# A change to a kernel

A Trainium2 kernel in raw Bass. Each change is traced through the code before it is run; then its result is given, and at the end why.

## The inputs

From the reference program:

~~~python
D_MODEL = 1024
BATCH = 1
SEQ = 128
DEPTH = 1
DEC_BATCH = 1
DEC_SEQ = 512
PAST_LEN = 128
GRID_W = 64
CHUNK = 128
GMLP_WIDTH = 1024
GMLP_GROUPS = 8
GMLP_GROUP_DIM = GMLP_WIDTH // GMLP_GROUPS
SSD_INNER = 2 * D_MODEL
SSD_HEADDIM = 64
SSD_HEADS = SSD_INNER // SSD_HEADDIM
SSD_GROUPS = 4
SSD_HPG = SSD_HEADS // SSD_GROUPS
SSD_STATE = 128
SSD_CONV = 5
SSD_CONV_CH = SSD_INNER + 2 * SSD_GROUPS * SSD_STATE
N_EXPERTS = 16
N_EXPERT_GROUPS = 4
EXPERTS_PER_GROUP = N_EXPERTS // N_EXPERT_GROUPS
TOP_K = 2
D_EXPERT = 512
N_MOD = 6
EPS = 1e-6
IN_PROJ_DIM = 2 * D_MODEL + 2 * GMLP_WIDTH + SSD_INNER + SSD_CONV_CH + 2 * SSD_HEADS
IN_SPLITS = (
    D_MODEL,
    2 * D_MODEL,
    2 * D_MODEL + GMLP_WIDTH,
    2 * D_MODEL + 2 * GMLP_WIDTH,
    2 * D_MODEL + 2 * GMLP_WIDTH + SSD_INNER,
    2 * D_MODEL + 2 * GMLP_WIDTH + SSD_INNER + SSD_CONV_CH,
    2 * D_MODEL + 2 * GMLP_WIDTH + SSD_INNER + SSD_CONV_CH + SSD_HEADS,
)
~~~

The reference program's inputs, by name, type and shape:

~~~text
x_prompt: float32 [1, 128, 1024]
x_sample: float32 [1, 512, 1024]
state_ssd: float32 [1, 1, 2, 32, 64, 128]
c: float32 [1, 1024]
c_ctx: float32 [1024]
w_mod: float32 [1, 1024, 6144]
b_mod: float32 [1, 6144]
norm1_w: float32 [1, 1024]
w_in: float32 [1, 1024, 9280]
gmlp_norm_w: float32 [1, 1024]
gmlp_ws: float32 [1, 8, 128, 128]
gmlp_bs: float32 [1, 8, 128]
conv_w: float32 [1, 5, 3072]
conv_b: float32 [1, 3072]
dt_bias: float32 [1, 2, 32]
a_log: float32 [1, 2, 32]
d_skip: float32 [1, 32]
ssd_norm_w: float32 [1, 2048]
w_branch_a: float32 [1, 1024, 1024]
w_branch_b: float32 [1, 2048, 1024]
w_out: float32 [1, 1024, 1024]
norm2_w: float32 [1, 1024]
router_w: float32 [1024, 16]
router_bias: float32 [16]
w_gate_e: float32 [1, 16, 1024, 512]
w_up_e: float32 [1, 16, 1024, 512]
w_down_e: float32 [1, 16, 512, 1024]
final_norm_w: float32 [1024]
~~~

## The kernel

This version passes the check below. Parts that the changes do not touch are left out, as marked.

~~~python
import concourse.bass as bass
from concourse import mybir
from contextlib import ExitStack
F32 = mybir.dt.float32
F32R = mybir.dt.float32r
BF16 = mybir.dt.bfloat16
I32 = mybir.dt.int32
U32 = mybir.dt.uint32
ALU = mybir.AluOpType
ACT = mybir.ActivationFunctionType
AX = mybir.AxisListType
P = 128
D = 1024
KD = D // P
# ... lines 15 to 22 left out
GW = HPG * HD
INNER = G * GW
KI = INNER // P
NE = 16
# ... lines 27 to 32 left out
NMB = 26
BIG = 1.0e30
O_H = 0
O_X = 10240
O_BC = 20480
O_TMP = 28160
O_MG = 33280
O_RAW = 38400
# ... lines 41 to 43 left out
REGIONS = (O_H, O_X, O_BC, O_TMP, O_MG, O_RAW, O_HL, O_K)
KOFF = dict(ident=0, le=128, ge=256, gt=384, lt=512, one=640, e128=768, pri16=784, pri4=800, thr=804, col=812, sel=840, end=842)
class Kit:
# ... lines 47 to 51 left out
        self.ps = ctx.enter_context(nc.psum_tensor("banks", [P, 8, 512], F32))
    def sem(self, name):
        self.sems.append(self.nc.alloc_semaphore(name=name))
        return self.sems[-1]
# ... lines 56 to 64 left out
    def at(self, off, *dims):
        n = 1
        for d in dims:
            n *= d
        first = max(o for o in REGIONS if o <= off)
        end = min(o for o in REGIONS + (ARENA,) if o >= off + n)
        t = self.placed(f"words_{first}_{end}", first, end - first, F32)
        return self.shaped(t[:, off - first:off - first + n], dims)
# ... lines 73 to 83 left out
    def const(self, name, n=P):
        return self.at(O_K, KOFF["end"])[:, KOFF[name]:KOFF[name] + n]
class Chain:
    def __init__(self, eng, sem):
        self.eng, self.sem, self.n = eng, sem, 0
# ... lines 89 to 93 left out
class Weights:
    def __init__(self, kit, stream, units):
        self.nc, self.units, self.count, self.first = kit.nc, units, units.shape[0], 0
        self.raw = kit.at(O_RAW, 2, UNIT)
# ... lines 98 to 106 left out
class Section(Weights):
    AHEAD = 2
    def __init__(self, stream, n):
        self.nc, self.units, self.count = stream.nc, stream.units, stream.count
# ... lines 111 to 118 left out
    def load(self, sp, i):
# ... lines 120 to 122 left out
        sp.dma_start(self.raw[:, i % 2, :], self.units[i]).then_inc(self.raw_loaded[i % 2], 16)
# ... lines 124 to 150 left out
        last = nc.tensor.matmul(out, lhs[1](k), rhs[0](k), start=False, stop=(k == nk - 1))
# ... lines 152 to 154 left out
        last = split3(nc, out(h), [lambda k, x=x: x[:, k, t * P:(t + 1) * P] for x in w],
                      [lambda k, x=x: x[:, k, h * HALF:(h + 1) * HALF] for x in moving], nk)
    return last
def token_part(nc, w, c, half, stationary, out):
    for k in range(4):
        kk = 4 * half + k
        rows = [x[:, kk, c * P:(c + 1) * P] for x in stationary]
        nc.tensor.matmul(out, rows[0], w[0][:, k, :], start=(kk == 0), stop=False)
        nc.tensor.matmul(out, rows[0], w[1][:, k, :], start=False, stop=False)
        last = nc.tensor.matmul(out, rows[1], w[0][:, k, :], start=False, stop=(kk == KD - 1))
# ... lines 165 to 169 left out
def stage_gmlp(kit, stream, io, scr):
    nc, ps = kit.nc, kit.ps
    WM = [kit.at(o, 4096) for o in (O_H, O_H + 5120, O_MG, O_BC + 2304)]
    RB = (4, 5, 7, 3)
    x = kit.at(O_X, NC, D)
    pos = kit.at(O_X + 5120, NC - 1, D)
    xn = kit.at(O_X + 5120, NC, D)
    cond = kit.at(O_TMP, 16)
    sc = kit.at(O_TMP + 16, KD, 32)
    row = kit.at(O_TMP + 272, 2048)
    bcol = kit.at(O_TMP + 2320, 2, KD)
    n1 = kit.at(O_TMP + 4128, KD)
    AS = kit.at(O_TMP + 4136, 2, KD, 2)
    xssq = kit.at(O_TMP + 4168, NC)
    xrr = kit.at(O_TMP + 4173, NC)
    xsq = kit.at(O_BC, D)
    xfull = kit.at(O_BC + 1024, 2, T)
    ht = hi, lo = kit.rnd(O_H, KD, T), kit.rnd(O_H + 5120, KD, T)
    ident, sel = kit.const("ident"), kit.const("sel", 2)
# ... lines 189 to 193 left out
    V = kit.at(O_X, NC, D)
    ya = kit.at(O_X + 5120, KD, T)
    ya_hi, ya_lo = kit.rnd(O_X + 5120, KD, T), kit.rnd(O_X + 10240, KD, T)
    full = kit.at(O_TMP, 2, T)
    wsT = kit.at(O_TMP + 1280, KD, P)
    bsb = kit.at(O_TMP + 2304, KD, P)
    nw = kit.at(O_TMP + 3328, KD)
    ssq = kit.at(O_TMP + 3336, NC)
    rr = kit.at(O_TMP + 3341, NC)
    sq = kit.at(O_TMP + 3400, D)
# ... lines 204 to 214 left out
    with nc.Block() as block:
        @block.sync
        def _(sp):
# ... lines 218 to 223 left out
            for j in range(4):
                sp.dma_start(WM[j], io["w_mod"][j]).then_inc(s_w[j], 16)
# ... lines 226 to 228 left out
            sp.dma_start(scr["xp"].rearrange("(c p) d -> p c d", p=P), x).then_inc(s_xp, 16)
# ... lines 230 to 233 left out
            sp.dma_start(bsb, io["gmlp_bs"].partition_broadcast(P)).then_inc(s_c, 16)
# ... lines 235 to 237 left out
        def _(pool):
            zero = kit.at(O_TMP + 4600, 512)
# ... lines 240 to 242 left out
            rows = [(scr["xs"], b) for b in range(NMB + 1)] + [(scr["ys"], b) for b in range(NE, NMB)]
            for dst, b in rows:
                pool.dma_start(dst[b * P:(b + 1) * P, :].rearrange("p (a d) -> p a d", a=2),
                               zero.unsqueeze(1).broadcast_to([P, 2, 512])).then_inc(s_zo, 16)
            pool.wait_ge(s_zo, 16 * len(rows))
        @block.tensor
        def _(pe):
            def add_parts(j):
                pe.wait_ge(s_part, j + 1)
                for q in range(4 * j, 4 * j + 4):
                    last = nc.tensor.matmul(ps[:, 6, 2 * q:2 * q + 2], row[:, q * P:(q + 1) * P], sel, start=True, stop=True)
                return last
            pe.wait_ge(s_k, 16)
            pe.wait_ge(s_act, 1)
            for j in range(4):
                pe.wait_ge(s_w[j], 16)
                for k in range(KD):
                    g = k % 4
                    last = nc.tensor.matmul(ps[32 * g:32 * g + 32, RB[j], :], sc[:, k, :], WM[j][:, k * 512:(k + 1) * 512],
                                            start=(k < 4), stop=(k >= 4))
                last.then_inc(s_row, 1)
                if j:
                    add_parts(j - 1)
            add_parts(3).then_inc(s_sum, 1)
# ... lines 267 to 276 left out
            def first_tile(k):
# ... lines 278 to 282 left out
                for c in range(NC):
                    rows = [v[:, k, c * P:(c + 1) * P] for v in ht]
                    o = ps[:, 3 + c, :]
                    nc.tensor.matmul(o, rows[0], whi, start=(k == 0), stop=False)
                    nc.tensor.matmul(o, rows[0], wlo, start=False, stop=False)
                    last = nc.tensor.matmul(o, rows[1], whi, start=False, stop=(k == KD - 1))
# ... lines 289 to 298 left out
            for i in range(2, 4):
                w.ready(pe, i)
                n, half = divmod(i, 2)
                for c in range(NC):
                    if n and half == 0 and c >= 3:
                        pe.wait_ge(s_vev, c - 2)
                    last = token_part(nc, w.parts(i, 4), c, half, ht, ps[:, (3 + NC * n + c) % 8, :])
                    if half and c < NC - 1:
# ... lines 307 to 340 left out
        def _(act):
            act.wait_ge(s_small, 48)
            act.wait_ge(s_pad, 1)
            nc.scalar.activation(sc[:, :, 0:2], cond.rearrange("p (k s) -> p k s", s=2), ACT.Silu).then_inc(s_act, 1)
# ... lines 345 to 359 left out
            for k in range(KD):
# ... lines 361 to 365 left out
                for st, src, cols in ((0, first, slice(0, P)), (1, rest, slice(P, T))):
# ... lines 367 to 409 left out
        def _(dve):
            ch = Chain(dve, s_dve)
            nc.vector.memset(sc, 0.0).then_inc(s_pad, 1)
# ... lines 413 to 417 left out
            ch.step(nc.vector.tensor_scalar(xssq, xssq, 1.0 / D, EPS, ALU.mult, ALU.add))
# ... lines 419 to 446 left out
            nc.vector.tensor_scalar(ssq, ssq, 1.0 / D, EPS, ALU.mult, ALU.add).then_inc(s_n, 1)
# ... lines 448 to 504 left out
def stage_conv(kit, stream, io):
    nc, ps = kit.nc, kit.ps
    nt = (INNER + 2 * G * P) // P
    n, W0 = nt // 2, 2 + T + 4
    pre, acc, post = kit.at(O_TMP, 2, W0), kit.at(O_TMP + 2 * W0, 2, W0 - 4), kit.at(O_TMP + 4 * W0 - 8, 2, T)
    cw, cb = kit.at(O_TMP + 4 * W0 + 1280, nt, TAPS), kit.at(O_TMP + 4 * W0 + 1400, nt)
# ... lines 511 to 513 left out
    ident = kit.const("ident")
# ... lines 515 to 524 left out
    DT, A = kit.at(O_TMP + 4480, NC, 64), kit.at(O_TMP + 4800, NC, 64)
    d_in, d_hl, d_pe, d_act, d_dve = (kit.sem("d_" + x) for x in ("in", "split", "pe", "act", "dve"))
    DT_STEPS = 16
    with nc.Block() as block:
        @block.sync
        def _(sp):
            sp.dma_start(raw, io["w_dt"]).then_inc(d_in, 16)
            sp.dma_start(bias, io["dt_bias"]).then_inc(d_in, 16)
            sp.dma_start(alog, io["a_log"].partition_broadcast(P)).then_inc(d_in, 16)
# ... lines 534 to 538 left out
        def _(pe):
# ... lines 540 to 561 left out
            for i in range(n):
                w.ready(pe, i)
                for t in range(2):
                    if i:
                        pe.wait_ge(s_pre, 3 * (2 * i + t - 1))
                    elif t:
# ... lines 568 to 621 left out
        def _(dve):
# ... lines 623 to 636 left out
            for odd in range(15, 1, -2):
                ch.sync()
                ch.step(nc.vector.scalar_tensor_tensor(out=q, in0=q, scalar=1.0 / odd, in1=s2, op0=ALU.add, op1=ALU.mult))
# ... lines 640 to 669 left out
def stage_gates(kit, stream, scr):
    nc, ps = kit.nc, kit.ps
    zs = kit.at(O_TMP, NC, 512)
    gs = kit.at(O_TMP + NC * 512, 2, T)
# ... lines 674 to 679 left out
    with nc.Block() as block:
# ... lines 681 to 685 left out
        def _(pe):
            for i in range(nz):
                w.ready(pe, i)
                n, half = divmod(i, 2)
                for c in range(NC):
                    m = NC * n + c
                    if half == 0 and m >= 8:
                        pe.wait_ge(s_silu, m - 7)
                    last = token_part(nc, w.parts(i, 4), c, half, ht, ps[:, (1 + m) % 8, :])
                    if half and c < NC - 1:
# ... lines 696 to 731 left out
        def _(pool):
            for n in range(nz // 2):
                for c in range(NC):
                    pool.wait_ge(s_silu, NC * n + c + 1)
                    pool.dma_start(scr["z"][c * P:(c + 1) * P, n * 512:(n + 1) * 512], zs[:, c, :]).then_inc(s_out[c], 16)
            for i in range(ng):
                for t in range(2):
                    pool.wait_ge(s_sig, 2 * i + t + 1)
                    pool.dma_start(scr["gb"][2 * i + t], gs[:, t, :]).then_inc(s_gout[t], 16)
            for c in range(NC):
                pool.wait_ge(s_out[c], 8 * nz)
            for t in range(2):
                pool.wait_ge(s_gout[t], 16 * ng)
def stage_ssd(kit, io, scr, out):
    nc, ps = kit.nc, kit.ps
    hF, hB0 = kit.at(O_H, 4, INNER), kit.at(O_H + 4 * INNER, INNER)
    hB1 = kit.at(O_HL, INNER)
    SLOTS = 4
    E = kit.at(O_HL + 2048, SLOTS, 1024)
    XT = kit.at(O_HL + 6144, 6, 256)
    SO = kit.at(O_TMP + 1792, 2, 512)
    CS = kit.at(O_HL + 5120, T)[0:64]
    XD = kit.at(O_K + 848, 2, 512)
    NCS = kit.at(O_TMP + 3360, 2, NC, 32)
    EX = kit.at(O_TMP, 6, NC, 32)
    DD = kit.at(O_TMP + 960, 2, NC, 32)
    CB = kit.at(O_TMP + 1280, 2, 2, P)
    OF = kit.at(O_TMP + 1792, 2, 2, 256)
    YK = kit.at(O_TMP + 2816, 2, 256)
# ... lines 761 to 769 stand in the diff
    BT, CT = kit.at(O_BC, G, T), kit.at(O_BC + 2560, G, T)
    sums = [(kit.const(m), d) for m, d in (("le", 0), ("gt", 0), ("one", 0), ("ge", 1), ("lt", 1), ("one", 1))]
    le, ge = kit.const("le"), kit.const("ge")
    names = ("states_loaded", "sums_done", "exps_done", "scales_done", "sums_turned", "sums_taken", "sums_stored", "gaps_done", "decays_done", "rows_timed",
             "cb_done", "cb_masked", "matrix_ready", "off_done", "off_scaled", "y_done", "skip_ready", "y_steps", "rest_ready", "state_product",
             "state_carried", "context_state")
    (states_loaded, sums_done, exps_done, scales_done, sums_turned, sums_taken, sums_stored, gaps_done, decays_done, rows_timed,
     cb_done, cb_masked, matrix_ready, off_done, off_scaled, y_done, skip_ready, y_steps, rest_ready, state_product,
     state_carried, context_state) = (kit.sem("s_" + x) for x in names)
    state_stored = [kit.sem(f"s_state_stored{j}") for j in range(2)]
    sums_spread = [kit.sem(f"s_sums_spread{k}") for k in range(4)]
    y_whole = kit.sem("y_whole")
# ... lines 782 to 788 stand in the diff
    ctx_states = [(d, 0, g) for d in range(2) for g in range(G)]
    fwd = [(0, c, g) for c in (1, 2, 3) for g in range(G)]
    bwd = [(1, c, g) for c in (4, 3, 2) for g in range(G)]
    states = ctx_states + fwd + bwd
    NX, NF = len(ctx_states), len(ctx_states) + len(fwd)
    bank_of = lambda x: 7 if x >= NF or x % 2 else 6
    hb = lambda c: (hB0, hB1)[(4 - c) % 2]
    x_at = {j: [] for j in range(NS)}
    for x in range(NX, NF):
        x_at[(x - NX) * 2 // 3].append(x)
    for x, (d, c, g) in enumerate(bwd):
        x_at[subs.index((c, g, 0))].append(NF + x)
    cols = lambda g: slice(g * GW, (g + 1) * GW)
    heads4 = lambda g, q: slice(g * HPG + 4 * q, g * HPG + 4 * q + 4)
    byhead = lambda v, n: v.rearrange("p (h n) -> p h n", h=n)
    def weigh(eng, ops, x):
        d, c, g = states[x]
        if x >= 2:
            eng.wait_ge(state_product, x - 1)
        ops.tensor_tensor(byhead(XD[:, x % 2, :], HPG), byhead(X[:, c, cols(g)], HPG),
                          DD[:, d, c, g * HPG:(g + 1) * HPG].unsqueeze(2).broadcast_to([P, HPG, HD]),
                          ALU.mult).then_inc(rows_weighed[x % 2], 1)
    NP = 4 * D // P
    early = {3: 0, 7: 1}
    EARLY = len(early)
    at_sub = {}
    for i in range(NP - EARLY):
        at_sub[i * NS // (NP - EARLY)] = EARLY + i
    with nc.Block() as block:
        @block.sync
# ... lines 819 to 828 stand in the diff
                if j >= SLOTS:
                    sp.wait_ge(y_done, j - SLOTS + 1)
                sp.dma_start(E[:, j % SLOTS, :], scr["sums"][:, n:n + 1024].partition_broadcast(P)).then_inc(sums_spread[j % SLOTS], 16)
            sp.dma_start(cond, io["cond"]).then_inc(cond_loaded, 16)
# ... lines 833 to 839 stand in the diff
            sp.wait_ge(sums_stored, 16 * 16)
            for j in range(SLOTS):
                spread(j)
            for x, (d, c, g) in enumerate(ctx_states):
# ... lines 844 to 869 stand in the diff
                c, g, q = subs[j]
                if j >= 3:
                    pool.wait_ge(y_done, j - 2)
                hs = heads4(g, q).start
                rows = byhead(X[:, c, g * GW + q * 256:g * GW + (q + 1) * 256], 4)
                dt = DT[:, c, :].rearrange("p (d h) -> p d h", d=2)[:, :, hs:hs + 4]
                nc.gpsimd.tensor_tensor(XT[:, 2 * (j % 3):2 * (j % 3) + 2, :].rearrange("p d (h n) -> p d h n", h=4),
                                        rows.unsqueeze(1).broadcast_to([P, 2, 4, HD]),
                                        dt.unsqueeze(3).broadcast_to([P, 2, 4, HD]), ALU.mult).then_inc(rows_timed, 1)
            def finish_y(j):
                c, g, q = subs[j]
                pool.wait_ge(off_scaled, j - N0 + 1)
                pool.wait_ge(skip_ready, j + 1)
                nc.gpsimd.tensor_tensor(OF[:, j % 2, 1, :], YK[:, j % 2, :], OF[:, j % 2, 1, :], ALU.add).then_inc(rest_ready, 1)
                pool.wait_ge(y_steps, j + 1)
                pool.wait_ge(rest_ready, j - N0 + 1)
                nc.gpsimd.tensor_tensor(X[:, c, g * GW + q * 256:g * GW + (q + 1) * 256], V1[:, j % 2, :], OF[:, j % 2, 1, :],
                                        ALU.add).then_inc(y_whole, 1)
            pool.wait_ge(scales_done, 2)
            for x in range(0, NX, 2):
# ... lines 890 to 907 left out
        def _(pe):
            def state(x):
                d, c, g = states[x]
                pe.wait_ge(rows_weighed[x % 2], x // 2 + 1)
                if x >= NF:
                    pe.wait_ge(state_carried, x - NX)
                elif x >= NX + 2:
                    pe.wait_ge(state_carried, x - NX - 1)
                elif x >= 2:
                    pe.wait_ge(context_state, x - 1)
                b, bt = bank_of(x), Bt[:, c, g * P:(g + 1) * P]
                if x < NX:
                    for q in range(4):
                        last = nc.tensor.matmul(ps[:, b, q * P:(q + 1) * P], XD[:, x % 2, q * P:(q + 1) * P], bt,
                                                start=True, stop=True)
                else:
                    last = nc.tensor.matmul(ps[:, b, :], bt, XD[:, x % 2, :], start=True, stop=True)
                last.then_inc(state_product, 1)
            def prepare(j):
                c, g, q = subs[j]
                if q == 0:
                    gi = j // 2
                    if gi:
                        pe.wait_ge(cb_masked, 2 * gi)
# ... lines 932 to 952 stand in the diff
            last.then_inc(sums_done, 1)
            for d, mask in ((0, le), (1, ge)):
                for c in range(NC):
                    o = ps[32 * d:32 * d + 32, 2 + c // 4, (c % 4) * P:(c % 4 + 1) * P]
                    last = nc.tensor.matmul(o, A[:, c, 32 * d:32 * d + 32], mask, start=True, stop=True)
            last.then_inc(sums_turned, 1)
            pe.wait_ge(cond_silu, 1)
# ... lines 960 to 967 stand in the diff
            def off(j):
                c, g, q = subs[j]
                if not c:
                    return
                n = j - N0
                if n >= 2:
                    pe.wait_ge(off_scaled, n - 1)
                elif n == 0:
                    pe.wait_ge(states_loaded, 48)
                elif n == 1:
                    pe.wait_ge(state_carried, NF - NX)
                if c == 4:
                    pe.wait_ge(state_carried, 8 + g + 1)
                else:
                    pe.wait_ge(state_carried, NF - NX + 4 * (3 - c) + g + 1)
                ct = CT[:, g, c * P:(c + 1) * P]
                w4 = slice(g * GW + q * 256, g * GW + (q + 1) * 256)
                nc.tensor.matmul(ps[:, 5 + j % 2, 0:256], ct, hF[:, c - 1, w4], start=True, stop=True)
                nc.tensor.matmul(ps[:, 5 + j % 2, 256:512], ct, hb(c)[:, w4], start=True, stop=True).then_inc(off_done, 1)
            prepare(0)
            prepare(1)
            off(0)
            for j, (c, g, q) in enumerate(subs):
                if j + 2 < NS:
                    prepare(j + 2)
                if j + 1 < NS:
                    off(j + 1)
                if j >= 2:
                    pe.wait_ge(y_steps, j - 1)
                pe.wait_ge(rows_timed, j + 1)
                pe.wait_ge(matrix_ready, j + 1)
                for h in range(4):
                    o = ps[:, 2 + j % 2, h * HD:(h + 1) * HD]
                    for d in range(2):
                        at = d * 512 + h * P
                        last = nc.tensor.matmul(o, E[:, j % SLOTS, at:at + P], XT[:, 2 * (j % 3) + d, h * HD:(h + 1) * HD],
                                                start=(d == 0), stop=(d == 1))
                last.then_inc(y_done, 1)
# ... lines 1006 to 1014 stand in the diff
            act.wait_ge(sc_clear, 1)
            nc.scalar.activation(sc[:, :, 0:2], cond.rearrange("p (k s) -> p k s", s=2), ACT.Silu).then_inc(cond_silu, 1)
            act.wait_ge(sums_done, 1)
            act.wait_ge(sums_turned, 1)
            nc.scalar.activation(CS, ps[0:64, 2:4, :].rearrange("p a b -> p (a b)")[:, 0:T], ACT.Copy).then_inc(sums_taken, 1)
            act.wait_ge(sums_taken, 1)
            stored = scr["sums"][0].rearrange("(c s d h t) -> s d h c t", c=NC, s=2 * G, d=2, h=4)
            for d in range(2):
                for k in range(2 * G):
                    act.dma_start(stored[k, d], CS[32 * d + 4 * k:32 * d + 4 * k + 4, :].rearrange("h (c t) -> h c t", c=NC)).then_inc(sums_stored, 16)
            for n in range(2):
                nc.scalar.activation(NCS[:, n, :, :].rearrange("p c h -> p (c h)"), ps[:, n, 0:160],
                                     ACT.Copy).then_inc(exps_done, 1)
            for n in range(2):
                nc.scalar.activation(EX[:, 3 * n:3 * n + 3, :, :].rearrange("p a b c -> p (a b c)"), ps[:, n, 0:480],
                                     ACT.Exp).then_inc(exps_done, 1)
            for x in range(NX):
                act.wait_ge(state_product, x + 1)
                if x >= 2:
                    act.wait_ge(state_stored[x % 2], 16 * (x // 2))
                nc.scalar.activation(SO[:, x % 2, :], ps[:, bank_of(x), :], ACT.Copy).then_inc(context_state, 1)
            for j, (c, g, q) in enumerate(subs):
                act.wait_ge(sums_spread[j % SLOTS], 16 * (j // SLOTS + 1))
                e = E[:, j % SLOTS, :]
                for d in range(2):
                    for h in range(4):
                        n, at = heads4(g, q).start + h, d * 512 + h * P
                        nc.scalar.activation(e[:, at:at + P], e[:, at:at + P], ACT.Relu, scale=-1.0,
                                             bias=NCS[:, d, c, n:n + 1]).then_inc(gaps_done, 1)
                act.wait_ge(gaps_done, 8 * j + 8)
                nc.scalar.activation(e, e, ACT.Exp, scale=-1.0).then_inc(decays_done, 1)
            for j in range(2):
                act.wait_ge(state_stored[j], 16 * NX // 2)
        @block.vector
        def _(dve):
            nc.vector.memset(sc, 0.0).then_inc(sc_clear, 1)
            dve.wait_ge(exps_done, 4)
            for d in range(2):
                nc.vector.tensor_tensor(DD[:, d, :, :], DT[:, :, 32 * d:32 * d + 32], EX[:, 3 * d + 1, :, :],
                                        ALU.mult).then_inc(scales_done, 1)
            def carry(x):
                d, c, g = states[x]
                if d == 0:
                    src, dst = hF[:, c - 1, cols(g)], hF[:, c, cols(g)]
                else:
                    src, dst = hb(c)[:, cols(g)], hb(c - 1)[:, cols(g)]
                    if c < 4:
                        dve.wait_ge(y_done, 8 * (5 - c))
                dec = EX[:, 3 * d + 2, c, g * HPG:(g + 1) * HPG].unsqueeze(2).broadcast_to([P, HPG, HD])
                n = x - NX
                nc.vector.tensor_tensor(byhead(HT_[:, x % 2, :], HPG), byhead(src, HPG), dec, ALU.mult).then_inc(scales_done, 1)
# ... lines 1066 to 1089 stand in the diff
                n = j - N0
                if n >= 2:
                    dve.wait_ge(y_whole, n - 1)
                elif n == 0:
                    for k in range(2):
                        dve.wait_ge(state_stored[k], 16 * NX // 2)
                dve.wait_ge(off_done, n + 1)
                scale = EX.rearrange("p (d a) c h -> p d a c h", d=2)[:, :, 0, c, heads4(g, q)]
                nc.vector.tensor_tensor(OF[:, j % 2, :, :].rearrange("p d (h n) -> p d h n", h=4),
                                        ps[:, 5 + j % 2, :].rearrange("p (d h n) -> p d h n", d=2, h=4),
                                        scale.unsqueeze(3).broadcast_to([P, 2, 4, HD]), ALU.mult).then_inc(off_scaled, 1)
            def take_y(j):
                c, g, q = subs[j]
                dve.wait_ge(y_done, j + 1)
                v = ps[:, 2 + j % 2, 0:256]
                if c:
                    dve.wait_ge(off_scaled, j - N0 + 1)
                    nc.vector.tensor_tensor(V1[:, j % 2, :], v, OF[:, j % 2, 0, :], ALU.add).then_inc(y_steps, 1)
                else:
                    dve.wait_ge(skip_ready, j + 1)
# ... lines 1110 to 1117 left out
                dve.wait_ge(cb_masked, 2 * (j // 2) + 2)
                dve.wait_ge(decays_done, j + 1)
                e = E[:, j % SLOTS, :].rearrange("p (d h t) -> p d h t", d=2, h=4)
                nc.vector.tensor_tensor(e, e, CB[:, (j // 2) % 2, :, :].unsqueeze(2).broadcast_to([P, 2, 4, P]),
                                        ALU.mult).then_inc(matrix_ready, 1)
            masks(0)
            decay_product(0)
            for j, (c, g, q) in enumerate(subs):
                if j + 1 < NS:
                    decay_product(j + 1)
                if j:
                    take_y(j - 1)
                if c:
                    scale_off(j)
                if j % 2 == 0 and j + 2 < NS:
                    masks(j // 2 + 1)
                for x in x_at[j - 1] if j else ():
                    if x >= NX + 4:
                        dve.wait_ge(state_carried, x - NX - 3)
                    carry(x)
# ... lines 1138 to 1144 stand in the diff
    Z = [kit.at(O_HL + o, INNER) for o in (UNIT, 3 * UNIT)]
    hi, lo = kit.rnd(O_H, KI, T), kit.rnd(O_BC, KI, T)
    nw, ssq, rr = kit.at(O_TMP + 2560, KI), kit.at(O_TMP + 2580, NC * G), kit.at(O_TMP + 2600, NC * G)
    sq = kit.at(O_TMP + 2656, GW)
    ident = kit.const("ident")
    (s_in, s_y, s_ms, s_root, s_r, s_sq, s_tr, s_hi, s_lo) = (
        kit.sem("n_" + x) for x in ("in", "y", "mean", "root", "scaled", "squares", "turned", "hi", "lo"))
    s_z = [kit.sem(f"n_z{j}") for j in range(2)]
    w = stream.section(0)
    bank = lambda c, g: 4 * (c % 2) + g
    with nc.Block() as block:
        @block.sync
        def _(sp):
            for c in range(NC):
                if c >= 2:
                    sp.wait_ge(s_y, c - 1)
                sp.dma_start(Z[c % 2], scr["z"][c * P:(c + 1) * P, :]).then_inc(s_z[c % 2], 16)
                if c == 1:
                    sp.dma_start(nw, io["ssd_nw"]).then_inc(s_in, 16)
            for i in w.to_load():
# ... lines 1165 to 1210 left out
        def _(dve):
            def mean(c):
                sl = slice(c * G, (c + 1) * G)
# ... lines 1214 to 1226 left out
            for c in range(NC):
                if c + 1 < NC:
                    mean(c + 1)
                for g in range(G):
                    dve.wait_ge(s_hi, KI * c + 4 * g + 4)
                    for q in range(4):
                        k, src = 4 * g + q, slice(c * P, (c + 1) * P)
# ... lines 1234 to 1239 left out
def stage_branch_b(kit, stream, scr):
# ... lines 1241 to 1244 left out
    gate, v = kit.at(O_TMP + 2560, 2, T), kit.at(O_TMP + 3840, 2, T)
# ... lines 1246 to 1248 left out
    with nc.Block() as block:
        @block.sync
        def _(sp):
            for i in range(8):
                if i >= 2:
                    sp.wait_ge(s_v, 2 * (i - 2) + 1)
                sp.dma_start(gate[:, i % 2, :], scr["gb"][i]).then_inc(s_g[i % 2], 16)
# ... lines 1256 to 1283 left out
T_G2, T_FN, T_RT = O_TMP, O_TMP + 2048, O_TMP + 3072
# ... lines 1285 to 1290 left out
        self.lt, self.one = (kit.at(T_RT + 64 + NE + k * P // 2, P // 2).bitcast(BF16) for k in range(2))
        self.work = T_RT + 64 + NE + P
def stage_out(kit, stream, io, scr, ex):
    nc, ps = kit.nc, kit.ps
    x2, h2 = kit.at(O_H, NC, D), kit.at(O_H + 5120, NC, D)
    merged = [kit.rnd(o, KD, T) for o in (O_X, O_X + 5120)]
    G1, S2, A2, N2 = kit.at(O_BC, 2, D), kit.at(O_BC + 2048, 2, D), kit.at(O_BC + 4096, 2, D), kit.at(O_BC + 6144, D)
    FN = kit.at(T_FN, D)
    hT = kit.at(O_MG, 2, KD, P)
    sq = kit.at(O_MG + 2176, D)
# ... lines 1301 to 1304 left out
    pick, unused = kit.at(O_MG + 4880, NE), kit.at(O_MG + 4900, 1)
    G2 = kit.at(T_G2, 2, D)
    ident = kit.const("ident")
# ... lines 1308 to 1314 left out
    s_clear, s_rw, s_pick, s_cast, s_table, s_g2 = (kit.sem("o_" + v) for v in ("clear", "router_weights", "pick", "masks", "table", "gate"))
    with nc.Block() as block:
        @block.sync
        def _(sp):
            sp.dma_start(x2, scr["xp"].rearrange("(c p) d -> p c d", p=P)).then_inc(s_x, 16)
            for q, dst in enumerate((G1, S2, A2)):
                for st in range(2):
                    sp.dma_start(dst[:, st, :], scr["mod"][st:st + 1, q * D:(q + 1) * D].partition_broadcast(P)).then_inc(s_in, 16)
            sp.dma_start(N2, io["norm2"].partition_broadcast(P)).then_inc(s_in, 16)
            sp.dma_start(FN, io["fnorm"].partition_broadcast(P)).then_inc(s_in, 16)
            sp.dma_start(r.bias, io["router_b"].partition_broadcast(P)).then_inc(s_in, 16)
# ... lines 1326 to 1329 left out
            for st in range(2):
                sp.dma_start(G2[:, st, :], scr["mod"][st:st + 1, 3 * D:4 * D].partition_broadcast(P)).then_inc(s_g2, 16)
# ... lines 1332 to 1336 left out
        def _(pool):
            nc.gpsimd.memset(rw, 0.0).then_inc(s_clear, 1)
            nc.gpsimd.tensor_tensor(pick, ident[:, 0:NE], ident[:, 32:32 + NE], ALU.add).then_inc(s_pick, 1)
            for k in (2, 3):
                pool.wait_ge(s_pick, k - 1)
                nc.gpsimd.tensor_tensor(pick, pick, ident[:, 32 * k:32 * k + NE], ALU.add).then_inc(s_pick, 1)
        @block.tensor
        def _(pe):
            def project(i, c):
                n, half = divmod(i, 2)
                if n and half == 0 and c >= 3:
                    pe.wait_ge(s_p, c - 2)
                last = token_part(nc, w.parts(i, 4), c, half, merged, ps[:, (3 + NC * n + c) % 8, :])
                if half and c < NC - 1:
                    last.then_inc(s_pe, 1)
                elif c == NC - 1:
# ... lines 1353 to 1360 left out
            def route(c):
# ... lines 1362 to 1364 left out
                for k in range(KD):
                    part = 32 * (k % 4)
                    last = nc.tensor.matmul(ps[part:part + 32, 7, 0:P], rw[:, k, :], hT[:, c % 2, k, :],
                                            start=(k < 4), stop=(k >= 4))
                last.then_inc(s_part, 1)
            def add_parts(c):
                pe.wait_ge(s_copied, c + 1)
                nc.tensor.matmul(ps[:, 0, c * NE:(c + 1) * NE], PT[:, c % 2, :], pick, start=True, stop=True).then_inc(s_sum, 1)
# ... lines 1373 to 1377 left out
            pe.wait_ge(s_pick, 3)
            turn(0)
            route(0)
            for c in (1, 2):
                turn(c)
                add_parts(c - 1)
                route(c)
            turn(3)
            add_parts(2)
# ... lines 1387 to 1389 left out
            add_parts(3)
            add_parts(4)
# ... lines 1392 to 1432 left out
        def _(dve):
            w.split_lo(dve, 1)
            nc.vector.tensor_copy(r.lt, kit.const("lt")).then_inc(s_cast, 1)
            nc.vector.tensor_copy(r.one, kit.const("one")).then_inc(s_cast, 1)
# ... lines 1437 to 1441 left out
            def norm(c):
                st = min(c, 1)
                dve.wait_ge(s_sq, c + 1)
                nc.vector.tensor_scalar(ssq[:, c:c + 1], ssq[:, c:c + 1], 1.0 / D, EPS, ALU.mult, ALU.add).then_inc(s_ms, 1)
# ... lines 1446 to 1454 left out
            for i in range(2):
                cols = slice(i * 512, (i + 1) * 512)
# ... lines 1457 to 1472 left out
def stage_route(kit, io, scr, ex):
    nc, ps = kit.nc, kit.ps
    r = Routing(kit)
    h2 = kit.at(O_H + 5120, NC, D)
    score = kit.at(O_MG + 4240, NC, NE)
    at = [r.work]
# ... lines 1479 to 1484 left out
    sel, selm, m1, m2, tmp, slot = (take(NC, NE) for _ in range(6))
# ... lines 1486 to 1495 left out
    pri16, pri4, e128, thr = (kit.const(n, k) for n, k in (("pri16", NE), ("pri4", NG), ("e128", NE), ("thr", 5)))
    col = kit.const("col", 26)
# ... lines 1498 to 1500 left out
    XB = kit.at(ex.rows, 2, D)
    xs = scr["xs"].rearrange("(b p) d -> b p d", p=P)
    with nc.Block() as block:
# ... lines 1504 to 1517 left out
        def _(dve):
# ... lines 1519 to 1529 left out
            do(tt(sel, score, over_c(r.bias), ALU.add))
            v = sel.rearrange("p c (g e) -> p (c g) e", e=4)
# ... lines 1532 to 1605 left out
        def _(pool):
            pool.wait_ge(s_ready, 1)
            for c in range(NC):
                for k in range(2):
                    pool.indirect_dma_start(out=scr["xs"], out_offset=bass.IndirectOffsetOnAxis(ap=r.slot[k][:, c:c + 1], axis=0),
# ... lines 1611 to 1621 left out
class Experts:
    def __init__(self, kit):
        self.kit, self.nc = kit, kit.nc
        self.raw = [kit.at(O_RAW + UNIT * q, UNIT) for q in range(6)]
        self.rows = O_X + 6 * UNIT
# ... lines 1627 to 1637 left out
    def index(self, u, j, q, more=0):
# ... lines 1639 to 1661 left out
def stage_experts(kit, io, scr, ex):
    nc, ps = kit.nc, kit.ps
    r = Routing(kit)
    XB, YB = kit.at(ex.rows, 2, D), kit.at(ex.rows + 2048, 2, D)
    AB = kit.at(ex.rows + 4096, FE)
    HB = [kit.rnd(O_MG + 1024 * i, KD, P) for i in range(2)]
    AT_ = [kit.rnd(O_MG + 2048 + 512 * i, 4, P) for i in range(2)]
    ident = kit.const("ident")
# ... lines 1670 to 1674 left out
    xs = scr["xs"].rearrange("(b p) d -> b p d", p=P)
    ys = scr["ys"].rearrange("(b p) d -> b p d", p=P)
    row = lambda ap: ap.rearrange("a p d -> (a p) d")
    inner = lambda eng: eng.value_load(r.table[0:1, NMB:NMB + 1], min_val=NE // 2 - 2, max_val=NMB // 2 - 2)
    expert = lambda eng, b: eng.value_load(r.table[0:1, bass.ds(b, 1)], min_val=0, max_val=NE - 1)
    after = lambda u, j: (1, j) if u == 0 else (0, j.plus(1))
    before = lambda u, j: (1, j.plus(-1)) if u == 0 else (0, j)
    count = lambda u, j, more=0: j.times(2, u + 1 + more)
    zero = Pair(None, 0)
    with nc.Block() as block:
# ... lines 1685 to 1732 left out
        def _(pe):
# ... lines 1734 to 1745 left out
            def gate_and_up(u, j):
# ... lines 1747 to 1750 left out
                for q in range(4):
# ... lines 1752 to 1754 left out
                    for k in range(4):
                        kk, cols = 4 * (q % 2) + k, slice(k * FE, (k + 1) * FE)
# ... lines 1757 to 1767 left out
            def down(u, j, ready):
# ... lines 1769 to 1773 left out
                for q in (4, 5):
                    unit_ready(ready[q - 4])
                    hi, lo = ex.hi[:, q % 3, :], ex.lo[:, q % 3, :]
                    for k in range(2):
                        kk = 2 * (q - 4) + k
                        for h in range(2):
                            o, cols = ps[:, 4 + h, :], slice(k * D + h * 512, k * D + (h + 1) * 512)
# ... lines 1781 to 1902 left out
def stage_combine(kit, scr, out):
    nc = kit.nc
    r = Routing(kit)
    x2 = kit.at(O_H, NC, D)
    G2, FN = kit.at(T_G2, 2, D), kit.at(T_FN, D)
    Y = kit.at(O_X, 2 * NC, D)
    sq, ssq, rr = kit.at(O_MG, D), kit.at(O_MG + 1024, NC), kit.at(O_MG + 1032, NC)
    O = kit.at(O_X + 2 * NC * D, NC, D)
# ... lines 1911 to 1914 left out
    with nc.Block() as block:
        @block.gpsimd
        def _(pool):
            for c in range(NC):
                for k in range(2):
                    pool.indirect_dma_start(out=Y[:, 2 * c + k, :], out_offset=None, in_=scr["ys"],
                                            in_offset=bass.IndirectOffsetOnAxis(ap=r.slot[k][:, c:c + 1], axis=0)).then_inc(s_y[c], 16)
        @block.vector
        def _(dve):
# ... lines 1924 to 1931 left out
            def mean(c):
                dve.wait_ge(s_sq, c + 1)
                nc.vector.tensor_scalar(ssq[:, c:c + 1], ssq[:, c:c + 1], 1.0 / D, EPS, ALU.mult, ALU.add).then_inc(s_ms, 1)
# ... lines 1935 to 1972 left out
def scratch(nc):
    dram = lambda name, shape: nc.dram_tensor(name, shape, F32, kind="Internal").ap()
    return dict(xp=dram("x_plus_pos", [T, D]), xs=dram("slot_rows", [(NMB + 1) * P, D]), ys=dram("expert_rows", [NMB * P, D]),
                z=dram("silu_z", [T, INNER]), gb=dram("gate_b", [KD, P, T]), sums=dram("decay_sums", [1, NC * 8192]), mod=dram("modulation", [2, 4 * D]))
def build(nc, io, out):
    with ExitStack() as ctx:
        kit, scr = Kit(nc, ctx), scratch(nc)
        stream = Weights(kit, "first", io["units"][0:40])
        ya = stage_gmlp(kit, stream, io, scr)
        stage_branch_a(kit, stream, ya)
        stage_conv(kit, stream, io)
        stage_gates(kit, stream, scr)
        stage_ssd(kit, io, scr, out)
        kit.recycle()
        stream = Weights(kit, "second", io["units"][40:52])
        stage_norm_y(kit, stream, io, scr)
        stage_branch_b(kit, stream, scr)
        ex = Experts(kit)
        stage_out(kit, stream, io, scr, ex)
        stage_route(kit, io, scr, ex)
        stage_experts(kit, io, scr, ex)
        stage_combine(kit, scr, out)
def host_layout(i):
    import numpy as np
    a = {k: np.asarray(v) for k, v in i.items()}
    w_in = a["w_in"][0]
    cut = [0, 1024, 2048, 3072, 4096, 6144, 9216, 9280]
    ga, gb, u, v, z, xbc, dt = [w_in[:, cut[j]:cut[j + 1]] for j in range(7)]
    def deep(w):
        return units(w, 512).reshape(-1, P, 2, UNIT).transpose(0, 2, 1, 3).reshape(-1, P, UNIT)
    def units(w, cols):
        r, n = w.shape
        return w.reshape(r // P, P, n // cols, cols).transpose(2, 1, 0, 3).reshape(n // cols, P, -1)
    stream = [deep(v), units(u, UC), units(ga, UC), units(a["w_branch_a"][0], UC), units(xbc, UC), deep(z),
              units(gb, UC), units(a["w_branch_b"][0], P), deep(a["w_out"][0])]
# ... lines 2008 to 2014 stand in the diff
    o["x"] = np.concatenate([a["x_prompt"][0], a["x_sample"][0]], 0)
    col = lambda w: w.reshape(-1, P).T
    o["norm1"] = col(a["norm1_w"][0])
    o["wsT"] = a["gmlp_ws"][0].transpose(2, 0, 1)
    o["gmlp_nw"] = col(a["gmlp_norm_w"][0])
    o["gmlp_bs"] = a["gmlp_bs"][0].reshape(1, -1)
    o["dt_bias"] = a["dt_bias"][0].reshape(64, 1)
    o["a_log"] = a["a_log"][0].reshape(1, 64)
    o["conv_w"] = a["conv_w"][0].reshape(TAPS, -1, P).transpose(2, 1, 0).reshape(P, -1)
    o["conv_b"] = col(a["conv_b"][0])
    o["state_t"] = a["state_ssd"][0, 0].reshape(2, INNER, P).transpose(0, 2, 1)
    o["d_skip"] = a["d_skip"].reshape(1, HEADS)
    o["ssd_nw"] = col(a["ssd_norm_w"][0])
    o["norm2"], o["fnorm"] = a["norm2_w"][0].reshape(1, D), a["final_norm_w"].reshape(1, D)
    o["router_w"], o["router_b"] = units(a["router_w"], NE)[0], a["router_bias"].reshape(1, NE)
    experts = lambda w: w.reshape(NE, w.shape[1] // P, P, w.shape[2]).transpose(0, 2, 1, 3).reshape(NE, P, -1)
    o["wg"], o["wu"], o["wd"] = experts(a["w_gate_e"][0]), experts(a["w_up_e"][0]), experts(a["w_down_e"][0])
    grid = 64
    omega = 1.0 / (10000.0 ** (np.arange(D // 4, dtype=np.float32) / np.float32(D // 4)))
    r = np.arange(LAT // grid, dtype=np.float32)[:, None] * omega
# ... lines 2035 to 2048 left out
    K[:, KOFF["sel"]:KOFF["sel"] + 2] = p % 32 == np.arange(2)
    o["consts"] = K
    return {k: np.ascontiguousarray(v) for k, v in o.items()}
def kernel(**inputs):
# ... lines 2053 to 2057 left out
    io = {k: nc.dram_tensor("in_" + k, v.shape, mybir.dt.from_np(v.dtype), kind="ExternalInput").ap()
          for k, v in arrays.items()}
    shapes = dict(y_prompt=(P, D), y_sample=(LAT, D), state=(2, INNER, P))
# ... lines 2061 to 2063 left out
    return (np.asarray(r["out_y_prompt"]).reshape(1, P, D), np.asarray(r["out_y_sample"]).reshape(1, LAT, D),
            np.asarray(r["out_state"]).reshape(1, 1, 2, HEADS, HD, P))
~~~

## The check

Each version is built for the chip and then run in the instruction-level simulator with its race detector on. The run must end, and the outputs must be finite and agree with the reference within bounds. A version can fail by a data race, a semaphore race, a deadlock, NaN or inf, wrong values, a read of memory that it has not written, or a refusal by the build. The simulator fills memory that was never written with NaN and refuses most reads of bytes that still belong to an earlier tile.

## Change 1, to the kernel above

~~~diff
--- before.py
+++ after.py
@@ -761,9 +761,9 @@
     DSK = kit.at(O_TMP + 3328, 32)
     HT_ = kit.at(O_RAW, 2, 512)
     V1 = kit.at(O_RAW + 1024, 2, 256)
-    WM, BM, MR = kit.at(O_RAW + 1536, 2, 1024), kit.at(O_RAW + 3584, 2, P), kit.at(O_RAW + 3840, 2, P)
+    WM, MR = kit.at(O_RAW + 1536, 2, 1024), kit.at(O_RAW + 3584, 512)
     cond, sc = kit.at(O_TMP + 4384, 16), kit.at(O_TMP + 3680, KD, 32)
-    MP = kit.at(O_TMP + 3936, 2, P)
+    MP = kit.at(O_TMP + 3936, 256)
     sel = kit.const("sel", 2)
     DT, A = kit.at(O_TMP + 4480, NC, 64), kit.at(O_TMP + 4800, NC, 64)
     X, Bt = kit.at(O_X, NC, INNER), kit.at(O_BC + 5120, NC, G * P)
@@ -782,7 +782,8 @@
     rows_weighed = [kit.sem(f"s_weighed{j}") for j in range(2)]
     cond_loaded, cond_silu, mod_done, mod_taken = (kit.sem("s_" + x) for x in ("cond", "cond_silu", "mod", "mod_row"))
     mod_part, mod_copied, sc_clear = (kit.sem("s_" + x) for x in ("mod_part", "mod_copied", "sc_clear"))
-    mod_weights, mod_bias, mod_stored = ([kit.sem(f"s_{x}{j}") for j in range(2)] for x in ("mod_weights", "mod_bias", "mod_stored"))
+    mod_weights = [kit.sem(f"s_mod_weights{j}") for j in range(2)]
+    mod_bias, mod_stored = kit.sem("s_mod_bias"), kit.sem("s_mod_stored")
     chunks = [0, 4, 3, 2, 1]
     subs = [(c, g, q) for c in chunks for g in range(G) for q in range(2)]
     NS, N0 = len(subs), 8
@@ -819,10 +820,15 @@
         def _(sp):
             def load_piece(i):
                 if i >= 2:
-                    sp.wait_ge(mod_done, i - 1)
+                    sp.wait_ge(mod_part, i - 1)
                 sp.dma_start(WM[:, i % 2, :], io["w_mod_rest"][i]).then_inc(mod_weights[i % 2], 16)
-            def load_bias(i):
-                sp.dma_start(BM[0:2, i % 2, :], io["b_mod"][:, 2 * D + i * P:2 * D + (i + 1) * P].partition_broadcast(2)).then_inc(mod_bias[i % 2], 16)
+            def load_bias(n):
+                if n:
+                    sp.wait_ge(mod_stored, 16 * n)
+                sp.dma_start(MR[0:2], io["b_mod"][:, 2 * D + n * 512:2 * D + (n + 1) * 512].partition_broadcast(2)).then_inc(mod_bias, 16)
+            def store_row(n):
+                sp.wait_ge(mod_taken, n + 1)
+                sp.dma_start(scr["mod"][:, 512 * n:512 * (n + 1)], MR[0:2]).then_inc(mod_stored, 16)
             def spread(j):
                 c, g, q = subs[j]
                 n = (c * 2 * G + 2 * g + q) * 1024
@@ -833,7 +839,6 @@
             load_piece(0)
             load_piece(1)
             load_bias(0)
-            load_bias(1)
             sp.dma_start(hF[:, 0, :], io["state_t"][0]).then_inc(states_loaded, 16)
             sp.dma_start(hB0, io["state_t"][1]).then_inc(states_loaded, 16)
             sp.dma_start(DSK, io["d_skip"].partition_broadcast(P)).then_inc(states_loaded, 16)
@@ -844,26 +849,22 @@
                 sp.wait_ge(context_state, x + 1)
                 sp.dma_start(out["state"][d, cols(g), :].rearrange("(q p) n -> p q n", p=P),
                              SO[:, x % 2, :].rearrange("p (q n) -> p q n", q=4)).then_inc(state_stored[x % 2], 16)
-            def store_piece(i):
-                if i < 0:
-                    return
-                if i + 2 < NP:
-                    load_piece(i + 2)
-                sp.wait_ge(mod_taken, i + 1)
-                if i + 2 < NP:
-                    load_bias(i + 2)
-                sp.dma_start(scr["mod"][:, P * i:P * (i + 1)], MR[0:2, i % 2, :]).then_inc(mod_stored[i % 2], 16)
-            for i in range(EARLY):
-                store_piece(i - 1)
+            load_piece(2)
             for j in range(NS):
                 if j + SLOTS < NS:
                     spread(j + SLOTS)
                 if j in at_sub:
-                    store_piece(at_sub[j] - 1)
-            store_piece(NP - 1)
+                    n, kp = divmod(at_sub[j], 4)
+                    if kp == 2 and n:
+                        store_row(n - 1)
+                    if at_sub[j] + 1 < NP:
+                        load_piece(at_sub[j] + 1)
+                    if kp == 3 and n:
+                        load_bias(n)
+            store_row(NP // 4 - 1)
+            sp.wait_ge(mod_stored, 16 * NP // 4)
             for j in range(2):
                 sp.wait_ge(state_stored[j], 16 * NX // 2)
-                sp.wait_ge(mod_stored[j], 16 * NP // 2)
         @block.gpsimd
         def _(pool):
             def time_rows(j):
@@ -932,21 +933,26 @@
                     nc.tensor.matmul(ps[:, 4, (gi % 2) * P:(gi % 2 + 1) * P], BT[:, g, c * P:(c + 1) * P],
                                      CT[:, g, c * P:(c + 1) * P], start=True, stop=True).then_inc(cb_done, 1)
             def modulate(i):
+                n, kp = divmod(i, 4)
                 pe.wait_ge(mod_weights[i % 2], 16 * (i // 2 + 1))
-                if i:
-                    pe.wait_ge(mod_copied, i)
-                else:
+                if i == 0:
                     pe.wait_ge(exps_done, 4)
-                for k in range(KD):
-                    part = 32 * (k % 4)
-                    last = nc.tensor.matmul(ps[part:part + 32, 0, 0:P], sc[:, k, :], WM[:, i % 2, k * P:(k + 1) * P],
-                                            start=(k < 4), stop=(k >= 4))
+                elif kp == 0:
+                    add_parts(n - 1)
+                for odd in range(2):
+                    for half in range(2):
+                        part, at = 32 * (odd + 2 * half), odd * 512 + half * 256
+                        last = nc.tensor.matmul(ps[part:part + 32, 0, 0:256], sc[:, 2 * kp + odd, :], WM[:, i % 2, at:at + 256],
+                                                start=(kp == 0), stop=(kp == 3))
                 last.then_inc(mod_part, 1)
-            def add_parts(i):
-                pe.wait_ge(mod_copied, i + 1)
-                if i:
-                    pe.wait_ge(mod_taken, i)
-                nc.tensor.matmul(ps[0:2, 1, 0:P], sel, MP[:, i % 2, :], start=True, stop=True).then_inc(mod_done, 1)
+            def add_parts(n):
+                pe.wait_ge(mod_copied, n + 1)
+                if n:
+                    pe.wait_ge(mod_taken, n)
+                for half in range(2):
+                    rows = slice(64 * half, 64 * half + 64)
+                    last = nc.tensor.matmul(ps[0:2, 1, half * 256:(half + 1) * 256], sel[rows], MP[rows], start=True, stop=True)
+                last.then_inc(mod_done, 1)
             for n, (mask, d) in enumerate(sums):
                 o = ps[:, n // 3, (n % 3) * 160:(n % 3 + 1) * 160]
                 last = nc.tensor.matmul(o, mask, A[:, :, 32 * d:32 * d + 32], start=True, stop=True)
@@ -960,8 +966,6 @@
             for x in range(NX):
                 state(x)
                 if x in early:
-                    if early[x]:
-                        add_parts(early[x] - 1)
                     modulate(early[x])
             pe.wait_ge(exps_done, 4)
             pe.wait_ge(sums_taken, 1)
@@ -1006,9 +1010,8 @@
                 for x in x_at[j]:
                     state(x)
                 if j in at_sub:
-                    add_parts(at_sub[j] - 1)
                     modulate(at_sub[j])
-            add_parts(NP - 1)
+            add_parts(NP // 4 - 1)
         @block.scalar
         def _(act):
             act.wait_ge(cond_loaded, 16)
@@ -1066,24 +1069,21 @@
                 dve.wait_ge(scales_done, 3 + n)
                 dve.wait_ge(state_product, x + 1)
                 nc.vector.tensor_tensor(dst, HT_[:, x % 2, :], ps[:, bank_of(x), :], ALU.add).then_inc(state_carried, 1)
-            def take_modulation(i):
-                if i < 0:
-                    return
-                dve.wait_ge(mod_done, i + 1)
-                if i >= 2:
-                    dve.wait_ge(mod_stored[i % 2], 16 * (i // 2))
-                dve.wait_ge(mod_bias[i % 2], 16 * (i // 2 + 1))
-                nc.vector.tensor_tensor(MR[0:2, i % 2, :], ps[0:2, 1, 0:P], BM[0:2, i % 2, :], ALU.add).then_inc(mod_taken, 1)
+            def take_modulation(n):
+                dve.wait_ge(mod_done, n + 1)
+                dve.wait_ge(mod_bias, 16 * (n + 1))
+                nc.vector.tensor_tensor(MR[0:2], ps[0:2, 1, :], MR[0:2], ALU.add).then_inc(mod_taken, 1)
             def take_part(i):
-                take_modulation(i - 1)
-                dve.wait_ge(mod_part, i + 1)
-                nc.vector.tensor_copy(MP[:, i % 2, :], ps[:, 0, 0:P]).then_inc(mod_copied, 1)
+                n, kp = divmod(i, 4)
+                if kp == 3:
+                    dve.wait_ge(mod_part, i + 1)
+                    nc.vector.tensor_copy(MP, ps[:, 0, 0:256]).then_inc(mod_copied, 1)
+                if kp == 1 and n:
+                    take_modulation(n - 1)
             dve.wait_ge(scales_done, 2)
             for x in range(NX):
                 if x % 2:
                     weigh(dve, nc.vector, x)
-                if x in early:
-                    take_part(early[x])
             dve.wait_ge(states_loaded, 48)
             def scale_off(j):
                 c, g, q = subs[j]
@@ -1138,7 +1138,7 @@
                 if j in at_sub:
                     take_part(at_sub[j])
             take_y(NS - 1)
-            take_modulation(NP - 1)
+            take_modulation(NP // 4 - 1)
 def stage_norm_y(kit, stream, io, scr):
     nc, ps = kit.nc, kit.ps
     X = kit.at(O_X, NC, INNER)
@@ -2008,7 +2008,7 @@
     o = {"units": np.concatenate(stream, 0)}
     o["w_dt"] = units(dt, 64)[0]
     o["w_mod"] = units(a["w_mod"][0][:, :2 * D], 512)
-    o["w_mod_rest"] = units(a["w_mod"][0][:, 2 * D:], P)
+    o["w_mod_rest"] = units(a["w_mod"][0][:, 2 * D:], 512).reshape(-1, P, 4, 1024).transpose(0, 2, 1, 3).reshape(-1, P, 1024)
     o["b_mod"] = a["b_mod"][0][None]
     o["b_mod_cols"] = a["b_mod"][0][:2 * D].reshape(-1, P).T
     o["cond"] = np.stack([a["c_ctx"], a["c"][0]], 0).reshape(2, KD, P).transpose(2, 1, 0).reshape(P, 16)
~~~

### Trace

1. Hunks in order.
- Buffers: BM goes, MR becomes 512 words at O_RAW+3584, MP 256 flat words.
- Semaphores: `mod_bias` and `mod_stored` become single.
- SP: `load_piece` gated by `mod_part`; `load_bias(n)` and `store_row(n)` work on 512-column rows; the loop and tail are rescheduled.
- PE: `modulate` accumulates four pieces in bank 0, columns 0:256; `add_parts(n)` makes two matmuls into bank 1; its call sites move.
- DVE: `take_modulation` adds in place in MR; `take_part` copies only at kp==3; the early calls go.
- Host: `w_mod_rest` becomes deep units of 1024 words.

2. Layout. `units(...,512)` gives (8, P, 4096) with k outer and column inner. Reshaping to (P, 4, 1024) and swapping gives piece i = 4n+kp, holding k = 2kp and 2kp+1, 512 columns each. `at = odd * 512 + half * 256` with `sc[:, 2 * kp + odd, :]` reads exactly that. NP = 32 pieces. The bias slice ends at 2048+8*512 = 6144, the whole of b_mod; the stored slice ends at 4096, the width of `scr["mod"]`. MR ends at O_RAW+4096, where the old MR ended, and MP keeps its 256 words. Layout and space agree.

3. Does the accumulation across pieces survive? `part = 32 * (odd + 2 * half)` gives quadrants 0, 32, 64, 96, each written once per piece. start at kp 0 clears bank 0 × that quadrant, and kp 1..3 add. By the Trainium skill's PSUM page, a first_mm elsewhere in the same bank and quadrant would break the sum. The printed matmuls between pieces use banks 2/3 (y), 4 (cb), 5/6 (off), 6/7 (state) and 1 (add_parts). The sums in bank 0 come before `pe.wait_ge(exps_done, 4)`. Nothing clears it midway. The stationary `sc[:, k, :]` has 32 columns, so all 128 partitions × 256 words are written; columns 2..31 of sc are zero from the memset.

4. Bank 0 reuse and MP. Piece 3 raises `mod_part` to 4, and `take_part(3)` waits for i+1 = 4 and copies. Piece 4 first calls `add_parts(0)`, which waits `mod_copied` >= 1 before the new start. MP is next written at piece 7, after `take_part(5)` has called `take_modulation(0)` and waited `mod_done` >= 1, so PE has read MP. In the middle, n=4: piece 16 waits mod_copied 4; piece 19's copy follows piece 17's wait for mod_done 4. This closes at `dve.wait_ge(mod_done, n + 1)`.

5. WM slots. `load_piece(i)` waits `mod_part` >= i-1; slot i%2 was last read by piece i-2, whose completion makes that count i-1. Piece 2 waits 1, piece 31 waits 30. A slot's earlier load was waited for by the earlier modulate, so its `mod_weights` increments are ordered. `load_piece(2)` follows the context stores and waits modulate(0) at state 3; no cycle.

6. Can SP stall the others? at_sub maps 30 pieces (2..31) to distinct subs of 40. At the sub of piece p SP loads p+1, so a modulate finds its load issued at an earlier sub. `store_row(n-1)` at p=4n+2 waits `mod_taken` n, set by DVE at 4n+1, an earlier sub. That DVE iteration j' needs the spread of at most j'+1, already issued, and PE work of iteration j'. PE's wait at 4n is for DVE's copy at 4n-1, also an earlier sub. No cycle.

7. MR and its counts. Row 0: bias at the start, in-place add at piece 5, store at 6, and `load_bias(1)` at 7 waits mod_stored 16. Row 1: `take_modulation(1)` at piece 9 waits mod_bias 32. Row 7: bias at piece 31, after the store of row 6 at 30. The tail runs add_parts(7) (mod_copied 8, mod_taken 7), take_modulation(7) (mod_bias 128), store_row(7), then the wait for 16*32//4 = 128. Each DMA on either semaphore is issued only after the preceding one was waited for, so no different set of increments can meet a wait.

8. `add_parts` itself. `rows = slice(64 * half, 64 * half + 64)` makes the contraction 64 partitions: `sel[rows]` is [64, 2] and `MP[rows]` [64, 256]. With p % 32 == 0 or 1 in sel, half 0 sums quadrants 0 and 1 and half 1 sums 2 and 3, so the values are correct. The second start clears bits left by the first but no data, and neither adds later. Start partitions 0 and 64 are legal row positions.

9. May the two matmuls overlap? Their operands start at partitions 0 and 64, so they occupy different row tiles. Both write `ps[0:2, 1, half * 256:(half + 1) * 256]`: bank 1, quadrant 0, disjoint columns. The Trainium skill's TensorE page says matmuls in distinct row groups run concurrently, starting about 4 ns apart. In-order completion does not keep their writes apart. Its PSUM page warns that different row tiles may not access one PSUM bank at the same time, that software must synchronise them, and that such writes into one bank × quadrant raise PSUM_COLLISION from four fp32 columns up. Here there are 256 columns.

10. Does any line order them? Between the two there is no wait; only the second carries `.then_inc(mod_done, 1)`. The old form used a single 128-row matmul, so it had no such pair. The neighbouring modulate matmuls use all 128 rows and write bank 0; their output quadrants differ only by column tile, which is allowed. DVE's read of bank 1 is fenced by mod_done, and the next add_parts by mod_taken. The suspicion therefore stands for this pair alone, first at `add_parts(0)` in piece 4 and in all eight rows.

11. Weighing. Layout, accumulation, buffer reuse, counts and stall paths all close. The one fault left is the unsynchronised pair of row-tiled writes into bank 1, quadrant 0, which occurs on every call. It is a PSUM bank conflict, and the values would otherwise be right. The remaining doubt is whether the check models concurrency between row tiles on one engine; if it orders TensorE by queue alone, the version passes. The forecast is a PSUM bank conflict at the first `add_parts`.

Verdict before the run: it fails with a data race (chance of passing: 40 in 100).

### Result

The version failed with a data race.

~~~text
PsumBankConflict: PSUM bank conflict (core 0): PE WRITE(banks) and the earlier PE WRITE(banks) both use PSUM bank 1, partitions 0-31, and nothing orders them: the earlier instruction is PE instruction #3786 and engine PE is only synchronized with PE instructions through #3775. PSUM collision: two Tensor Engine matmuls from different row tiles (stationary operands at SBUF partitions 0 and 64, tiling mode 64x32) write the same PSUM bank quadrant (partitions 0-1 and 0-1) without ordering. The PE array runs different row tiles of one tiling mode concurrently; on trn2 this is NRT error 1004 (PSUM_COLLISION) at 4 or more fp32 columns per matmul and silently wrong sums at 1-2 columns.
Prior Instruction I-6128 :  PE Matmult wait:S[s_mod_copied]>=1 out=[dt.float32@banks_set+512:[[4096, 2], [1, 256]]] in=[dt.float32@words_28160_33280_56_set+3936:[[5120, 64], [1, 256]], dt.float32@words_50688_52992_59_set+840:[[2304, 64], [1, 2]]] start_tensor_calc=True stop_tensor_calc=True tile_size=(64, 32) tile_position=(0, 0) 
Current Instruction I-6129 :  PE Matmult out=[dt.float32@banks_set+768:[[4096, 2], [1, 256]]] in=[dt.float32@words_28160_33280_56_set+331616:[[5120, 64], [1, 256]], dt.float32@words_50688_52992_59_set+148296:[[2304, 64], [1, 2]]] start_tensor_calc=True stop_tensor_calc=True tile_size=(64, 32) tile_position=(64, 0)  update:S[s_mod]++1
~~~

## Trying a fix

Steps 9 and 10 found it. PE instruction #3786 (I-6129, row tile at partition 64) and I-6128 (row tile at 0) are the two halves in `add_parts(0)`, writing words 768 and 512 of `banks`. The first needs a completion count that PE awaits before the second.

~~~diff
--- before.py
+++ after.py
@@ -952,6 +952,7 @@
                 for half in range(2):
                     rows = slice(64 * half, 64 * half + 64)
-                    last = nc.tensor.matmul(ps[0:2, 1, half * 256:(half + 1) * 256], sel[rows], MP[rows], start=True, stop=True)
-                last.then_inc(mod_done, 1)
+                    if half:
+                        pe.wait_ge(mod_done, 2 * n + 1)
+                    nc.tensor.matmul(ps[0:2, 1, half * 256:(half + 1) * 256], sel[rows], MP[rows], start=True, stop=True).then_inc(mod_done, 1)
             for n, (mask, d) in enumerate(sums):
                 o = ps[:, n // 3, (n % 3) * 160:(n % 3 + 1) * 160]
@@ -1071,5 +1072,5 @@
                 nc.vector.tensor_tensor(dst, HT_[:, x % 2, :], ps[:, bank_of(x), :], ALU.add).then_inc(state_carried, 1)
             def take_modulation(n):
-                dve.wait_ge(mod_done, n + 1)
+                dve.wait_ge(mod_done, 2 * n + 2)
                 dve.wait_ge(mod_bias, 16 * (n + 1))
                 nc.vector.tensor_tensor(MR[0:2], ps[0:2, 1, :], MR[0:2], ALU.add).then_inc(mod_taken, 1)
~~~

PE now starts the second half only after the first has completed. Each row adds two to `mod_done`, so DVE waits for 2n+2 before reading bank 1 or reusing MP; the next row's first increment follows `mod_taken`. The wait needs only an earlier PE matmul, so it adds no cycle. The count ends at 16, and no other printed line waits on it. The remaining risk is a second fault behind this early stop. Chance of passing: 88 in 100.

The patched version passed the check.

The pass confirms that the wait orders the two halves and that the new counts close; the patched version was not run on a chip. The patch cures the fault and gives up only the overlap of the two halves. One number in the cause is misplaced: "PE instruction #3786 (I-6129" should name I-6128, since the message calls #3786 "the earlier instruction". No other printed pair needs the same mend.

## Why change 1 failed

The deciding rule is in the message and in the Trainium skill's PSUM page: different row tiles may not access one bank at the same time, and software must order them.

Before the change, one 128-row matmul with `sel` and one slot of `MP`, `MP[:, i % 2, :]`, did the sum over all 128 partitions, so no second row tile existed.

A chip would be harmed: the skill page measured error 1004 at four or more columns, and these have 256 (this kernel was not run there).

The trace in hindsight. The forecast was right. Steps 8 and 9 decided it, and step 10 found no ordering line. The message confirms the pair and the first call, `add_parts(0)`. The doubt in step 11, whether the check models row tiles of one engine running together, is settled: it does. Step 3 covers only printed matmuls. The patched version keeps the accumulation and buffers of steps 3 to 7 and changes only the counts of `mod_done`, so those closures fit its pass.

To carry over. When a change splits a TensorE contraction by partition range, check whether the pieces become different row tiles of one tiling mode writing one PSUM bank and quadrant with no wait or explicit drain between them; disjoint columns and queue order do not protect such a pair.
